# A change to a kernel

A Trainium2 kernel in Tile for eight cores. Each change is traced through the code before it is run; then its result is given, and at the end why.

## The inputs

From the reference program:

~~~python
D_MODEL = 2048
BATCH = 1
SEQ = 512
DEPTH = 1
CHUNK = 64
CONV_WIDTH = D_MODEL
CONV_K = 3
SSM_WIDTH = D_MODEL // 2
SSM_GROUP = 16
SSM_GROUPS = SSM_WIDTH // SSM_GROUP
SSM_STATE = 64
DT_MIN = 0.001
DT_MAX = 0.1
RMS_EPS = 1e-6
_SIZES = (CONV_WIDTH, CONV_WIDTH, CONV_WIDTH, CONV_WIDTH,
          SSM_WIDTH, SSM_WIDTH,
          D_MODEL, D_MODEL)
N_IN = int(sum(_SIZES))
SPLITS = tuple(int(s) for s in np.cumsum(_SIZES)[:-1])
D_MIX = D_MODEL
WIDTH_A = D_MIX // 2
WIDTH_B = D_MIX - WIDTH_A
CHUNK_2 = 128
HEADS_A = 8
DH_A = WIDTH_A // HEADS_A
HEADS_B = 16
DH_B = WIDTH_B // HEADS_B
Q_BLOCK = 128
EPS = 1e-6
SPLIT_SIZES = (WIDTH_A, WIDTH_A, WIDTH_A, WIDTH_B, WIDTH_B, WIDTH_B, WIDTH_B, HEADS_B)
D_IN = sum(SPLIT_SIZES)
_drawn_inputs = setup_float32
def setup_float32(seed=0):
    out = dict(first_inputs(seed))
    for name, value in second_inputs(seed + 1).items():
        if name != "x":
            out[name + "_2"] = value
    return out
def setup_float32(seed=0):
    import zlib
    import numpy as np
    out = dict(_drawn_inputs(seed))
    spreads = {}
    factors = {'norm_g': 5.152,
     'a_re': 64.0,
     'a_im': 64.0,
     'log_dt': 64.0,
     'b_re': 64.0,
     'b_im': 64.0,
     'c_re': 64.0,
     'c_im': 64.0,
     'b_glu': 200.0,
     'b_ada_2': 4.881,
     'ln_v_b_2': 8.0,
     'd_skip': 3.435,
     'w_glu': 4.84,
     'w_out_b': 2.993}
    for name, (base, spread) in spreads.items():
        noise = np.random.default_rng([zlib.crc32(name.encode()), seed]).standard_normal(out[name].shape)
        drawn = base * np.exp(spread * noise) if base else spread * noise
        out[name] = __import__('jax').numpy.asarray(drawn.astype(out[name].dtype))
    for name, factor in factors.items():
        out[name] = (out[name] * factor).astype(out[name].dtype)
    return out
def setup_inputs():
    return {k: jnp.asarray(v).astype(jnp.bfloat16) for k, v in setup_float32(0).items()}
~~~

## The kernel

This version passes the check below. Parts that the changes do not touch are left out, as marked.

~~~python
import math
import numpy as np
import concourse.bass as bass
from concourse import mybir
_AX = ("core_a", "core_b", "hbm")
def input_shard_spec():
    col3 = (None, None, _AX)
    grp = (None, _AX, None)
    return {
        "x": col3, "norm_g": (None, _AX),
        "conv_w": col3, "w_out_a": col3, "w_glu": col3, "w_out_b": col3, "w_o": col3, "w_out_2": col3,
        "a_re": grp, "a_im": grp, "log_dt": (None, _AX),
        "b_re": (None, _AX, None, None), "b_im": (None, _AX, None, None),
        "c_re": (None, _AX, None, None), "c_im": (None, _AX, None, None),
        "d_skip": grp, "b_glu": (None, _AX), "final_g": (_AX,),
        "norm_g_2": (None, _AX), "ln_v_g_2": (None, _AX), "ln_v_b_2": (None, _AX),
        "w_s_2": (None, _AX, None, None), "b_s_2": (None, _AX, None), "b_f_2": (None, _AX),
        "final_g_2": (_AX,),
    }
def kernel(tc, ins, outs):
    nc = tc.nc
    BF, F32 = mybir.dt.bfloat16, mybir.dt.float32
    A = mybir.AluOpType
    ACT = mybir.ActivationFunctionType
    X = mybir.AxisListType.X
    V, S, G, T, SY = nc.vector, nc.scalar, nc.gpsimd, nc.tensor, nc.sync
    out = outs[0]
    GRP = [list(range(8))]
    D, EPS, TWO_PI = 2048, 1e-6, 6.283184
    MAGIC = 12582912.0
# ... lines 31 to 46 left out
    with es:
# ... lines 48 to 53 left out
        ET = mybir.EngineType
        es.enter_context(tc.manual_schedule(engines={ET.PE, ET.DVE, ET.Activation, ET.SP, ET.Pool}))
        def acc(shape, dt=F32):
            return pacc.tile(shape, dt, name="acc", tag="acc")
        def aux(shape, dt=F32):
            return paux.tile(shape, dt, name="aux", tag="aux")
        def sb(shape, dt, name, tag=None, bufs=None):
            kw = {}
            if bufs:
                kw["bufs"] = bufs
            return ap_.tile(shape, dt, name=name, tag=tag or name, **kw)
        def table(name):
            S.preload_act_table_set(name)
        xs = sb([128, 4, 256], BF, "xs", tag="xq")
        SY.dma_start(out=xs[:], in_=ins["x"][0].rearrange("(k p) n -> p k n", p=128))
        cb = cp.tile([128, 448], BF, name="cb")
        S.dma_start(out=cb[:, 0:128], in_=cb_d[:, 0:128])
        gcb = cp.tile([128, 2], BF, name="gcb")
        S.dma_start(out=gcb[:], in_=ins["norm_g"][0].rearrange("(b p) -> p b", p=128))
        pid = SY.partition_id()
        def slab(i):
            return wp.tile([128, 16, 258 if i == 5 else 256], BF, name="w", tag="w%d" % i)
        def wcol(src, off, n):
            return src[0, :, bass.ds(pid * n + off, n)].rearrange("(k p) n -> p k n", p=128)
        def wfull(src):
            return src[0].rearrange("(k p) n -> p k n", p=128)
# ... lines 80 to 85 left out
        prow2 = cp.tile([8, 128], BF, name="prow2")
        SY.dma_start(out=prow2[0:4, :], in_=ins["a_re"][0].rearrange("(q a) p -> q (a p)", a=2))
        SY.dma_start(out=prow2[4:8, :], in_=ins["a_im"][0].rearrange("(q a) p -> q (a p)", a=2))
        ldt = cp.tile([4, 2], BF, name="ldt")
        SY.dma_start(out=ldt[:], in_=ins["log_dt"][0].rearrange("(q a) -> q a", a=2))
        prow = cp.tile([64, 128], BF, name="prow")
# ... lines 92 to 99 left out
        cf = cp.tile([128, 580], F32, name="cf")
        epst = cp.tile([128, 2], F32, name="epst")
# ... lines 102 to 110 left out
        def warm(n):
            for _ in range(n):
                T.matmul(p_wz[:], lhsT=wz[:, 0:128], rhs=wz[:], start=True, stop=True)
# ... lines 114 to 118 left out
        gcol = cp.tile([128, 2], F32, name="gcol")
# ... lines 120 to 122 left out
        hT = gp_.tile([128, 8, 2, 512], BF, name="hT", tag="gA")
        sxg = gp_.tile([128, 8, 4], F32, name="sxg")
        shg = gp_.tile([128, 8, 2], F32, name="shg")
        ybg = gp_.tile([128, 8, 512], BF, name="ybg")
        yag = gp_.tile([128, 8, 2, 512], BF, name="yag", tag="gB")
        yb2g = gp_.tile([128, 8, 512], BF, name="yb2g")
        def bc(cc, i, dst, src, pat):
            cc.remote_dma_broadcast_einops(dst, src, remote_sem=cc.sems[i], repeat=pat)
            cc.wait_inc(cc.sems[i], 16, acquire=[dst])
# ... lines 132 to 148 left out
        bre = cp.tile([128, 4, 16], BF, name="bre")
        bim = cp.tile([128, 4, 16], BF, name="bim")
# ... lines 151 to 156 left out
        def gated_slab(i):
            t = slab(i)
            V.tensor_copy(t[0:1, 0, 0:1], hown[0:1, 1, 511:512])
            return t
# ... lines 161 to 171 left out
        cfb = cp.tile([128, 388], BF, name="cfb")
        SY.dma_start(out=cfb[:], in_=cf_d[:, :])
        cld = cp.tile([128, 2, 2, 64], BF, name="cld")
# ... lines 175 to 181 left out
        def load_ad(s):
            t = slab(0) if s == 2 else gated_slab((4, 6)[s])
            SY.dma_start(out=t[:, :, 0:256], in_=wcol(ins["w_ada_2"], 2048 * s, 256))
            w_ad.append(t)
# ... lines 186 to 194 left out
        bad_bc = cp.tile([128, 256], BF, name="bad_bc")
        SY.dma_start(out=bad_bc[:], in_=ins["b_ada_2"][0, bass.ds(pid * 256 + 4096, 256)].unsqueeze(0).partition_broadcast(128))
        fg_bc = cp.tile([128, 256], BF, name="fg_bc")
        SY.dma_start(out=fg_bc[:], in_=ins["final_g"][:].unsqueeze(0).partition_broadcast(128))
        fg2_bc = cp.tile([128, 256], BF, name="fg2_bc")
        SY.dma_start(out=fg2_bc[:], in_=ins["final_g_2"][:].unsqueeze(0).partition_broadcast(128))
        lnb_bc = cp.tile([128, 128], BF, name="lnb_bc")
        SY.dma_start(out=lnb_bc[:], in_=ins["ln_v_b_2"][:, :].partition_broadcast(128))
        bf_bc = cp.tile([128, 2], BF, name="bf_bc")
        SY.dma_start(out=bf_bc[:], in_=ins["b_f_2"][:, :].partition_broadcast(128))
        wsl = cp.tile([128, 128], BF, name="wsl")
        SY.dma_start(out=wsl[:], in_=ins["w_s_2"][0, 0])
        bsr = cp.tile([1, 128], BF, name="bsr")
# ... lines 208 to 224 left out
        def load_late(src, which):
# ... lines 226 to 238 left out
            else:
                late["w2"] = slab(4)
                V.tensor_copy(late["w2"][0:1, 0, 0:1], src)
                for q in range(2):
                    SY.dma_start(out=late["w2"][:, 8 * q:8 * q + 8, 0:256], in_=wfull(ins["w_out_2"])[:, 8 * q:8 * q + 8])
        def proj(w, coff):
            ps = acc([128, 512])
            for kt in range(16):
                T.matmul(ps[:], lhsT=w[:, kt, coff:coff + 128], rhs=hT[:, kt // 2, kt % 2, :], start=(kt == 0), stop=(kt == 15))
            return ps
        ps_v = [acc([128, 512]) for _ in range(2)]
        def v_piece(c, hh):
            o = slice(256 * hh, 256 * hh + 256)
            for b in range(2):
                for r in range(8):
                    T.matmul(ps_v[b][:, o], lhsT=w_v[:, 2 * r + c, 128 * b:128 * b + 128], rhs=hT[:, r, c, o],
                             start=(r + c + hh == 0), stop=(r + c == 8), skip_group_check=True)
# ... lines 256 to 260 left out
        ldrow = cp.tile([4, 2, 64], BF, name="ldrow")
        V.tensor_copy(ldrow[:], ldt[:].unsqueeze(2).to_broadcast([4, 2, 64]))
        pc = cp.tile([128, 8], F32, name="pc")
# ... lines 264 to 289 left out
        def turns(ap, scr):
            V.tensor_scalar(scr, ap, MAGIC, MAGIC, A.add, A.subtract)
            yield
            V.tensor_tensor(ap, ap, scr, A.subtract)
        def weave(*gens):
            gens = list(gens)
            while gens:
                for g in list(gens):
                    try:
                        next(g)
                    except StopIteration:
                        gens.remove(g)
# ... lines 302 to 322 left out
        def split2(dst, src):
            V.tensor_copy(dst[:, 0], src)
            V.tensor_tensor(dst[:, 1], src, dst[:, 0], A.subtract)
        def bcast_rows(ps, hl, n):
            for k in range(n):
                for w in range(2):
                    T.matmul(ps[:, 128 * k:128 * k + 128], lhsT=hl[:, w, k:k + 1].to_broadcast([128, 128]), rhs=identb,
                             start=(k + w == 0), stop=(w == 1), skip_group_check=True)
        def scales():
            V.tensor_copy(sxs[:, 0], sx[:])
            yield
            V.tensor_tensor(sxs[:, 1], sx[:], sxs[:, 0], A.subtract)
            yield
# ... lines 336 to 422 left out
        qc = cp.tile([128, 34], F32, name="qc")
# ... lines 424 to 433 left out
        def conv(b):
            V.scalar_tensor_tensor(cn[:, b], cv[:, b, 1:513], cwc(1, b), cn[:, b], A.mult, A.add)
            V.scalar_tensor_tensor(cn[:, b], cv[:, b, 2:514], cwc(2, b), cn[:, b], A.mult, A.add)
            G.tensor_tensor(cn[:, b], cn[:, b], rx[:], A.mult)
# ... lines 438 to 453 left out
        for ri in range(2):
# ... lines 455 to 459 left out
            else:
                S.copy(bt[:, ri], p_bt[:])
        ctb = sb([128, 2, 128], BF, "ctb")
        p_ct = aux([128, 2, 128], BF)
        for ri in range(2):
            T.transpose(p_ct[:, ri], cld[:, ri].rearrange("p a b -> p (a b)"), identb)
        V.tensor_copy(ctb[:, 0], p_ct[:, 0])
        V.tensor_scalar(ctb[:, 1], p_ct[:, 1], -1.0, None, A.mult)
        ps_z = proj(w_uz, 128)
        zth = sb([128, 512], BF, "zth", tag="sgz", bufs=2)
# ... lines 470 to 479 left out
        ctm = sb([128, 2, 128], F32, "ctm")
        G.tensor_tensor(ctm[:], ctb[:], glm.unsqueeze(1).to_broadcast([128, 2, 128]), A.mult)
        cow = sb([128, 2, 4, 16], F32, "cow")
        ctv = ctm[:].rearrange("p r (g a c) -> p r g a c", g=4, a=2)
# ... lines 484 to 507 left out
        for hh in range(2):
            p_k = aux([128, 4, 128])
            for t in range(4):
                for ri in range(2):
                    T.matmul(p_k[:, t], lhsT=bazf[:, 4 * hh + t, ri], rhs=ctb[:, ri], start=(ri == 0), stop=(ri == 1))
            S.copy(kl[:, 4 * hh:4 * hh + 4], p_k[:])
        G.tensor_scalar(dg0[:], identf, qc[:, 32:33], None, A.mult)
# ... lines 515 to 520 left out
        def ada_mv(s):
            for b in range(2):
                for kt in range(16):
                    T.matmul(p_m[:, 2 * s + b:2 * s + b + 1], lhsT=w_ad[s][:, kt, 128 * b:128 * b + 128], rhs=cndb[:, kt:kt + 1],
                             start=(kt == 0), stop=(kt == 15), skip_group_check=True)
# ... lines 526 to 546 left out
        def za(b):
            ps = proj(w_za, 128 * b)
            zt = sb([128, 512], BF, "zt", tag="sgz", bufs=2)
            zr = sb([128, 512], F32, "zr", tag=("zr1", "zr0")[b])
            V.tensor_tensor(zr[:], ps[:], rx[:], A.mult)
            S.activation(zt[:], zr[:], ACT.Tanh, scale=0.5)
            zp = sb([128, 512], BF, "zp", tag=("yb2", "sgl")[b])
            V.scalar_tensor_tensor(zp[:], zt[:], 1.0, zr[:], A.add, A.mult)
            V.tensor_tensor(ya[:, b], zp[:], cn[:, b], A.mult)
            bc(cc, 4 + b, yag[:, :, b], ya[:, b], "R p t -> S p R t")
# ... lines 557 to 576 left out
        def sgate(dst, w, b):
            ps = proj(w, 128 * b)
            zr = sb([128, 512], F32, "zr", tag=("zr1", "zr0")[b])
            V.tensor_tensor(zr[:], ps[:], rx[:], A.mult)
            S.activation(dst[:, b], zr[:], ACT.Tanh, scale=0.5)
# ... lines 582 to 606 left out
        mg = gp_.tile([128, 2, 2, 8, 256], BF, name="mg", tag="gA")
        h2g = gp_.tile([128, 2, 2, 8, 258], BF, name="h2g")
        stg = gp_.tile([128, 2, 8, 4], F32, name="stg")
# ... lines 610 to 636 left out
        FB = ((w_qk, 0), (w_qk, 128), (late["ug"], 0), (late["ug"], 128))
# ... lines 638 to 645 left out
        def shift_a():
            p_s = aux([128, 4])
            for i, o in enumerate((0, 130)):
                for kt in range(16):
                    T.matmul(p_s[:, i:i + 1], lhsT=w_nv[:, kt, o:o + 128], rhs=sht[:, kt:kt + 1], start=(kt == 0), stop=(kt == 15))
            for kt in range(16):
                T.matmul(p_s[:, 2:4], lhsT=sht[:, kt:kt + 1].to_broadcast([128, 128]), rhs=w_nv[:, kt, 128:130], start=(kt == 0), stop=(kt == 15))
            split2(shl, p_s[:, 0:2])
            V.tensor_tensor(shb[:, 128:130], p_s[:, 2:4], bf_bc[:], A.add)
        def shift_b():
            p_sh = aux([128, 256])
            bcast_rows(p_sh, shl, 2)
            S.copy(shb[:, 0:128], p_sh[:, 0:128])
            S.copy(shb[:, 130:258], p_sh[:, 128:256])
# ... lines 660 to 662 left out
        def w_o(h, b):
            tk = slice(256 * h, 256 * h + 256)
            ps = acc([128, 256])
            for k in range(2):
                for r in range(8):
                    T.matmul(ps[:], lhsT=w_wo[:, 2 * r + k, 128 * b:128 * b + 128], rhs=mg[:, h, k, r],
                             start=(r + k == 0), stop=(r + k == 8))
            V.scalar_tensor_tensor(x1[b][:, tk], ps[:], 0.5, xotf[:, b, tk], A.mult, A.add)
            V.tensor_scalar(h2o[:, h, b], x1[b][:, tk], coef[:, b:b + 1], None, A.mult)
            bc(cc, 4 + 2 * h + b, h2g[:, h, b, :, 0:256], h2o[:, h, b], "R p t -> S p R t")
            S.activation(sqs[h][:, 0, b], x1[b][:, tk], ACT.Square)
            S.activation(sqs[h][:, 1, b], x1[b][:, tk], ACT.Square, scale=qc[:, 16 + b:17 + b])
        def w_o_stats(h):
            p_st = aux([128, 4])
            for t in range(2):
                for q in range(2):
                    for b in range(2):
                        T.matmul(p_st[:, 2 * t + q:2 * t + q + 1], lhsT=sqs[h][:, q, b, 128 * t:128 * t + 128], rhs=onesb[:, 0:1],
                                 start=(b == 0), stop=(b == 1))
            sto = sb([128, 4], F32, "sto", bufs=2)
            V.tensor_copy(sto[:], p_st[:])
            bc(cc, 8 + h, stg[:, h], sto[:], "R p s -> S p R s")
# ... lines 685 to 687 left out
        FB = FB + ((late["g2"], 0),)
# ... lines 689 to 692 left out
        w_o(1, 1)
        load_late(h2o[0:1, 1, 1, 0:1], "w2")
        w_w2 = late["w2"]
        rs1 = sb([128, 2, 2, 2], F32, "rs1")
        rb = sb([128, 512], F32, "rb", tag="rx")
# ... lines 698 to 704 left out
        I32 = mybir.dt.int32
        def rsq(x, shape, E, n=3):
            y = sb(shape, F32, "rsy", bufs=2)
            u = sb(shape, F32, "rsu", bufs=2)
            E.tensor_scalar(y[:].bitcast(I32), x.bitcast(I32), -0.5, float(0x5F3759DF), A.mult, A.add)
            yield
            for it in range(n):
                E.tensor_tensor(u[:], y[:], y[:], A.mult)
                yield
                if E is V:
                    V.scalar_tensor_tensor(u[:], u[:], -0.5, x, A.mult, A.mult)
                    yield
                    V.scalar_tensor_tensor(x if it == n - 1 else y[:], u[:], 1.5, y[:], A.add, A.mult)
                    yield
                else:
                    E.tensor_tensor(u[:], u[:], x, A.mult)
                    E.tensor_scalar(u[:], u[:], -0.5, 1.5, A.mult, A.add)
                    E.tensor_tensor(x if it == n - 1 else y[:], u[:], y[:], A.mult)
        R1 = lambda tb: rs1[:, tb // 2, tb % 2, 0:1]
        RR = lambda tb: rs1[:, tb // 2, tb % 2, 1:2]
        dgs = {}
        def stats(h):
# ... lines 727 to 735 left out
            yield
            yield from rsq(q, [128, 2, 2], V)
            dg = sb([128, 2, 2], BF, "dg", bufs=2)
            V.tensor_copy(dg[:, 0], q[:, :, 1])
# ... lines 740 to 742 left out
        def stats2(h):
            p_r = aux([128, 256])
            bcast_rows(p_r, dgs[h], 2)
            S.copy(rb[:, 256 * h:256 * h + 256], p_r[:])
        lst = [sb([128, 2, 2], F32, "lst", bufs=2) for _ in range(2)]
        gvs = [sb([128, 2, 128], F32, "gv_", tag=("vs", "cv")[h]) for h in range(2)]
        tvs = [sb([128, 2, 130], F32, "tv", bufs=2) for h in range(2)]
        def nv_mm(h, t):
            ps = acc([128, 258])
            for k in range(2):
                for r in range(8):
                    T.matmul(ps[:], lhsT=h2g[:, h, k, r, 128 * t:128 * t + 128], rhs=w_nv[:, 2 * r + k],
                             start=(r + k == 0), stop=(r + k == 8))
            return ps
        def nv_ev(h, t, ps):
            tb = 2 * h + t
            tv, gv_ = tvs[h], gvs[h]
            V.scalar_tensor_tensor(tv[:, t], ps[:, 0:130], RR(tb), shb[:, 0:130], A.mult, A.add)
            V.scalar_tensor_tensor(vn[:, tb], ps[:, 130:258], RR(tb), shb[:, 130:258], A.mult, A.add)
            S.activation(gv_[:, t], tv[:, t, 0:128], ACT.Gelu, accum_out=lst[h][:, t, 0:1])
            sj = sb([128, 128], BF, "sj", tag="ctb")
            S.activation(sj[:], gv_[:, t], ACT.Square, accum_out=lst[h][:, t, 1:2])
            if t == 1:
                bc(cc, h, lng[:, h], lst[h][:].rearrange("p t s -> p (t s)"), "R p s -> S p R s")
        def fm_mm(h, i):
            w, o = FB[i]
            n = 256 if h else 257
            ps = acc([128, n])
            for k in range(2):
                for r in range(8):
                    T.matmul(ps[:], lhsT=w[:, 2 * r + k, o:o + 128], rhs=h2g[:, h, k, r, 0:n], start=(r + k == 0), stop=(r + k == 8))
            if h == 0:
                V.tensor_copy(bfm[:, i:i + 1], ps[:, 256:257])
                if i == 0:
                    V.tensor_scalar(bfm[:, 5:6], ps[:, 256:257], -0.125, None, A.mult)
                if i > 2:
                    V.tensor_scalar(bfh[:, i:i + 1], ps[:, 256:257], 0.5, None, A.mult)
            return ps
        def fm_t(h, i, ps):
            t = sb([128, 256], F32, "fmt", tag=("ut", "sp", "sgl")[i % 3])
            V.tensor_tensor(t[:], ps[:, 0:256], rb[:, 256 * h:256 * h + 256], A.mult)
            return t
        def q_ev(h, ps):
            t = fm_t(h, 0, ps)
            for hd in range(2):
                hs = slice(64 * hd, 64 * hd + 64)
                S.activation(qz[hs, hd, 256 * h:256 * h + 256], t[hs], ACT.Identity, scale=-0.125, bias=bfm[hs, 5:6])
        def k_ev(h, ps):
            t = fm_t(h, 1, ps)
            S.activation(kt_[:, 256 * h:256 * h + 256], t[:], ACT.Identity, bias=bfm[:, 1:2])
        quads = [sb([128, 4, 256], F32, "quad", tag=("um", "xq")[h]) for h in range(2)]
        yos = [sb([128, 2, 256], BF, "yo", tag=("yb2", "zbs")[h]) for h in range(2)]
        def u_ev(h, ps):
            t = fm_t(h, 2, ps)
            S.activation(quads[h][:, 0], t[:], ACT.Gelu, bias=bfm[:, 2:3])
        def ga1(h, ps):
            t = fm_t(h, 3, ps)
            S.activation(quads[h][:, 1], t[:], ACT.Tanh, scale=0.5, bias=bfh[:, 3:4])
            return t
        def ga2(h, t):
            qd = quads[h]
            V.tensor_scalar(qd[:, 2], t[:], bfm[:, 3:4], None, A.add)
            V.scalar_tensor_tensor(qd[:, 2], qd[:, 1], 1.0, qd[:, 2], A.add, A.mult)
            V.tensor_tensor(qd[:, 0], qd[:, 0], qd[:, 2], A.mult)
        def gb1(h, ps):
            qd = quads[h]
            t = fm_t(h, 4, ps)
            S.activation(qd[:, 1], t[:], ACT.Tanh, scale=0.5, bias=bfh[:, 4:5])
            return t
        def gb2(h, t):
            qd = quads[h]
            V.tensor_scalar(qd[:, 3], t[:], bfm[:, 4:5], None, A.add)
            V.scalar_tensor_tensor(qd[:, 3], qd[:, 1], 1.0, qd[:, 3], A.add, A.mult)
        mns, vls, mus, mxs = {}, {}, {}, {}
        def forget_a(h):
            zf = tvs[h][:, :, 128:130]
            mn = sb([128, 2, 2], F32, "mn", bufs=2)
            V.scalar_tensor_tensor(mn[:], zf, -1.0, zf, A.mult, A.min)
            S.activation(mn[:], mn[:], ACT.Exp)
            S.activation(mn[:], mn[:], ACT.Ln, bias=epst[:, 1:2])
            V.tensor_scalar(zf, zf, 0.0, None, A.min)
            mns[h] = mn
        def forget_m(h):
            zf, mn = tvs[h][:, :, 128:130], mns[h]
            V.tensor_tensor(mn[:], zf, mn[:], A.subtract)
            mh = sb([128, 2, 2, 2], BF, "mh", bufs=2)
            V.tensor_copy(mh[:, 0], mn[:])
            V.tensor_tensor(mh[:, 1], mn[:], mh[:, 0], A.subtract)
            mns[h] = mh
        def forget_b(h):
            mh = mns[h]
            p_f = aux([128, 2, 256])
            for hd in range(2):
                lh = lambda w, t: mh[:, w, t, hd:hd + 1].to_broadcast([128, 128])
                for w in range(2):
                    T.matmul(p_f[:, hd, 0:128], lhsT=lh(w, 0), rhs=cfb[:, 0:128], start=(w == 0), stop=(w == 1))
                for w in range(2):
                    T.matmul(p_f[:, hd, 128:256], lhsT=lh(w, 0), rhs=onesb, start=(w == 0), stop=False)
                    T.matmul(p_f[:, hd, 128:256], lhsT=lh(w, 1), rhs=cfb[:, 0:128], start=False, stop=(w == 1))
            if h == 0:
                S.copy(nf[:, :, 0:256], p_f[:])
            else:
                for hd in range(2):
                    S.activation(nf[:, hd, 256:512], p_f[:, hd], ACT.Identity, bias=nf[:, hd, 255:256])
        def sgu(h, E):
            ls = sb([128, 2, 2], F32, "ls", bufs=2)
            V.tensor_reduce(ls[:].rearrange("p t s -> p (t s)"), lng[:, h].rearrange("p r s -> p s r"), X, A.add)
            yield
            mu = sb([128, 2], F32, "mu", bufs=2)
            E.tensor_scalar(mu[:], ls[:, :, 0], 1.0 / 1024, None, A.mult)
            yield
            vr = sb([128, 2], F32, "vr", bufs=2)
            E.tensor_tensor(vr[:], mu[:], mu[:], A.mult)
            yield
            E.tensor_scalar(ls[:, :, 1], ls[:, :, 1], 1.0 / 1024, None, A.mult)
            E.tensor_tensor(vr[:], ls[:, :, 1], vr[:], A.subtract)
            yield
            E.tensor_scalar(vr[:], vr[:], 0.0, EPS, A.max, A.add)
            yield
            yield from rsq(vr[:], [128, 2], E)
            mus[h] = (mu, vr)
        def sgu_v(h):
            mu, vr = mus[h]
            vls[h] = []
            for t in range(2):
                vl = sb([128, 128], BF, "vl", bufs=2)
                V.tensor_scalar(vl[:], gvs[h][:, t], mu[:, t:t + 1], vr[:, t:t + 1], A.subtract, A.mult)
                vls[h].append(vl)
        def sgu2(h):
            ps = aux([128, 256])
            for t in range(2):
                T.matmul(ps[:, 128 * t:128 * t + 128], lhsT=vls[h][t][:], rhs=wt[:], start=True, stop=True)
            mx_ = sb([128, 2, 128], F32, "mx_")
            V.scalar_tensor_tensor(mx_[:], ps[:].rearrange("p (t c) -> p t c", t=2), lg5[:],
                                   btl[:].unsqueeze(1).to_broadcast([128, 2, 128]), A.mult, A.add)
            mxs[h] = mx_
        def sgu3(h):
            mx_ = mxs[h]
            V.tensor_tensor(yos[h][:, 0], mx_[:].rearrange("p t c -> p (t c)"), quads[h][:, 0], A.mult)
            bc(cc, 2 + 2 * h, yg[:, h, 0], yos[h][:, 0], "R p t -> S p R t")
        prs, sms, ons = {}, {}, {}
        def att_l(qb):
            K = 128 * (qb + 1)
            prs[qb] = sb([128, 2, 512], BF, "pr", tag=("t4a", "hown")[qb % 2])
            sms[qb] = sb([128, 4], F32, "sm", bufs=2)
            for hd in range(2):
                hs = slice(64 * hd, 64 * hd + 64)
                ps = acc([128, 512])
                T.matmul(ps[:, 0:K], lhsT=qz[:, hd, 128 * qb:128 * qb + 128], rhs=kt_[:, 0:K], start=True, stop=False, skip_group_check=True)
                T.matmul(ps[:, K - 128:K], lhsT=identb, rhs=cmask, start=False, stop=True, skip_group_check=True)
                lg = sb([128, 512], F32, "lg", tag=("ang", "trg")[hd])
                mx = sms[qb][:, hd:hd + 1]
                sm = sms[qb][:, 2 + hd:3 + hd]
                V.tensor_tensor_reduce(lg[:, 0:K], ps[:, 0:K], nf[:, hd, 0:K], 1.0, 3.0e38, A.add, A.min, mx)
                S.activation(prs[qb][:, hd, 0:K], lg[:, 0:K], ACT.Exp, scale=-1.0, bias=mx, accum_out=sm)
        ptl = {}
        def att_t(qb):
            ptl[qb] = []
            V.reciprocal(sms[qb][:, 2:4], sms[qb][:, 2:4])
            for hd in range(2):
                pt = aux([128, 4, 128], BF)
                for kb in range(qb + 1):
                    T.transpose(pt[:, kb], prs[qb][:, hd, 128 * kb:128 * kb + 128], identb)
                pts = sb([128, 4, 128], BF, "pts", tag=("kl", "rho")[hd])
                (S.copy if hd and qb > 1 else V.tensor_copy)(pts[:, 0:qb + 1], pt[:, 0:qb + 1])
                ptl[qb].append(pts)
        def att_v(qb):
            on = sb([128, 128], BF, "on", bufs=2)
            po = aux([128, 128])
            for hd in range(2):
                hs = slice(64 * hd, 64 * hd + 64)
                for kb in range(qb + 1):
                    T.matmul(po[:, hs], lhsT=ptl[qb][hd][:, kb], rhs=vn[:, kb, hs], start=(kb == 0), stop=(kb == qb))
            V.scalar_tensor_tensor(on[:].rearrange("p (h d) -> p h d", h=2), po[:].rearrange("p (h d) -> p h d", h=2), 0.5,
                                   sms[qb][:, 2:4].unsqueeze(2).to_broadcast([128, 2, 64]), A.mult, A.mult)
            ons[qb] = on
        def att_f(qb):
            h, t = qb // 2, qb % 2
            o = slice(128 * t, 128 * t + 128)
            p_o = aux([128, 128], BF)
            T.transpose(p_o[:], ons[qb][:], identb)
            V.tensor_tensor(yos[h][:, 1, o], p_o[:], quads[h][:, 3, o], A.mult)
            bc(cc, (3, 14, 5, 15)[qb], yg[:, h, 1, :, o], yos[h][:, 1, o], "R p t -> S p R t")
        pfin = {}
        def w2(tb, a):
            h, t = tb // 2, tb % 2
            first = tb not in pfin
            if first:
                pfin[tb] = acc([128, 256])
            for r in range(8):
                T.matmul(pfin[tb][:], lhsT=yg[:, h, a, r, 128 * t:128 * t + 128], rhs=w_w2[:, 8 * a + r, 0:256],
                         start=(first and r == 0), stop=(not first and r == 7))
        def run(g):
            for _ in g:
                pass
        pays, sos, oos = {}, {}, {}
        def final_a(tb):
            ps = pfin[tb]
            x2 = sb([128, 256], F32, "x2", tag="sgz", bufs=2)
            V.tensor_tensor(x2[:], ps[:], x1n[:, tb], A.add)
            pay = sb([128, 256], BF, "pay", bufs=2)
            sj2 = sb([128, 256], BF, "sj2", tag="mx_")
            ps2 = sb([128, 1], F32, "ps2", bufs=2)
            S.activation(sj2[:], x2[:], ACT.Square, accum_out=ps2[:])
            V.tensor_tensor(pay[:], x2[:], fg2_bc[:], A.mult)
            pays[tb] = (pay, ps2)
        def final_b(tb):
            pay, ps2 = pays[tb]
            bc(cc, 10 + tb, osg[:, tb], ps2[:], "R p c -> S p (R c)")
            bc(cc, 6 + tb, og[:, tb], pay[:], "R p c -> S p R c")
        def final(tb):
            final_a(tb)
            final_b(tb)
        def out_scale(tb):
            so = sb([128, 1], F32, "so", bufs=2)
            V.tensor_reduce(so[:], osg[:, tb], X, A.add)
            if tb == 0:
                G.tensor_scalar(so[:], so[:], 1.0 / D, EPS, A.mult, A.add)
                run(rsq(so[:], [128, 1], G))
            else:
                S.activation(so[:], so[:], ACT.Ln, scale=1.0 / D, bias=epsc)
                S.activation(so[:], so[:], ACT.Exp, scale=-0.5)
            sos[tb] = so
        def out_part(tb, q, E):
            if tb not in oos:
                oos[tb] = sb([128, 8, 256], BF, "oo", tag=("um", "bt", "xq", "baz")[tb])
            oo, so = oos[tb], sos[tb]
            if E is V:
                V.tensor_scalar(oo[:, 4 * q:4 * q + 4], og[:, tb, 4 * q:4 * q + 4], so[:], None, A.mult)
            else:
                S.activation(oo[:, 4 * q:4 * q + 4], og[:, tb, 4 * q:4 * q + 4], ACT.Copy, scale=so[:])
            SY.dma_start(out=out[0, 128 * tb:128 * tb + 128, 1024 * q:1024 * q + 1024],
                         in_=oo[:, 4 * q:4 * q + 4].rearrange("p r c -> p (r c)"))
        def gate_w2(i):
            G.tensor_tensor(w_w2[:, 2 * i:2 * i + 2, 0:256], w_w2[:, 2 * i:2 * i + 2, 0:256],
                            gate[:].unsqueeze(1).to_broadcast([128, 2, 256]), A.mult)
        def resid(tb):
            p_xn = aux([128, 256])
            for b in range(2):
                T.transpose(p_xn[:, 128 * b:128 * b + 128], x1[b][:, 128 * tb:128 * tb + 128], identf)
            S.activation(x1n[:, tb], p_xn[:], ACT.Copy, scale=R1(tb))
            G.tensor_tensor(x1n[:, tb], x1n[:, tb], fg_bc[:], A.mult)
        table("gelu_and_others")
        run(stats(0))
        ps0 = nv_mm(0, 0)
        w_o_stats(1)
        _ctx.close()
        yg = gp_.tile([128, 2, 2, 8, 256], BF, name="yg", tag="gB")
        og = gp_.tile([128, 4, 8, 256], BF, name="og", tag="gA")
        osg = gp_.tile([128, 4, 8], F32, name="osg")
        lng = gp_.tile([128, 2, 8, 4], F32, name="lng")
        cc = _ctx.enter_context(tc.collective(replica_groups=GRP, shared_outs=[yg[:], og[:], osg[:], lng[:]], sems=16))
        nv_ev(0, 0, ps0)
        nv_ev(0, 1, nv_mm(0, 1))
        psu = fm_mm(0, 2)
        stats2(0)
        u_ev(0, psu)
        table("natural_log_exp_and_others")
        forget_a(0)
        table("exp_and_others")
        psq = fm_mm(0, 0)
        gate_w2(0)
        gate_w2(1)
        forget_m(0)
        q_ev(0, psq)
        psk = fm_mm(0, 1)
        k_ev(0, psk)
        weave(stats(1), sgu(0, V))
        sgu_v(0)
        for i in range(2, 8):
            gate_w2(i)
        psa = fm_mm(0, 3)
        forget_b(0)
        ga2(0, ga1(0, psa))
        psb = fm_mm(0, 4)
        stats2(1)
        att_l(0)
        gb2(0, gb1(0, psb))
        psn = nv_mm(1, 0)
        sgu2(0)
        sgu3(0)
        att_l(1)
        att_t(0)
        psn1 = nv_mm(1, 1)
        resid(0)
        resid(1)
        att_v(0)
        table("gelu_and_others")
        nv_ev(1, 0, psn)
        psu = fm_mm(1, 2)
        nv_ev(1, 1, psn1)
        att_t(1)
        att_f(0)
        u_ev(1, psu)
        table("natural_log_exp_and_others")
        forget_a(1)
        table("exp_and_others")
        psq = fm_mm(1, 0)
        run(sgu(1, G))
        att_v(1)
        q_ev(1, psq)
        forget_m(1)
        psk = fm_mm(1, 1)
        att_f(1)
        k_ev(1, psk)
        forget_b(1)
        resid(2)
        resid(3)
        w2(0, 0)
        w2(0, 1)
        final(0)
        psa = fm_mm(1, 3)
        sgu_v(1)
        sgu2(1)
        ta_ = ga1(1, psa)
        att_l(3)
        att_l(2)
        out_scale(0)
        psb = fm_mm(1, 4)
        att_t(3)
        ga2(1, ta_)
        sgu3(1)
        gb2(1, gb1(1, psb))
        out_part(0, 0, V)
        w2(1, 0)
        att_v(3)
        att_t(2)
        out_part(0, 1, S)
        table("natural_log_exp_and_others")
        w2(1, 1)
        att_f(3)
        att_v(2)
        final_a(1)
        w2(2, 0)
        att_f(2)
        final_b(1)
        w2(3, 0)
        w2(3, 1)
        final(3)
        w2(2, 1)
        final(2)
        out_scale(1)
        out_part(1, 0, V)
        out_part(1, 1, V)
        out_scale(3)
        out_part(3, 0, V)
        out_part(3, 1, V)
        out_scale(2)
        out_part(2, 0, V)
        out_part(2, 1, S)
        _ctx.close()
~~~

## The check

Each version is built for the chip and then run in the instruction-level simulator with its race detector on. The run must end, and the outputs must be finite and agree with the reference within bounds. A version can fail by a data race, a semaphore race, a deadlock, NaN or inf, wrong values, a read of memory that it has not written, or a refusal by the build. The simulator fills memory that was never written with NaN and refuses most reads of bytes that still belong to an earlier tile. Tile gives a tile its slot at its first write; tiles of one tag take their slots in the order in which the code first writes them, while other ready work may be reordered; a deadlock over slots is found when the kernel is built.

## Change 1, to the kernel above

~~~diff
--- before.py
+++ after.py
@@ -958,7 +958,7 @@
             V.tensor_reduce(so[:], osg[:, tb], X, A.add)
             if tb == 0:
                 G.tensor_scalar(so[:], so[:], 1.0 / D, EPS, A.mult, A.add)
-                run(rsq(so[:], [128, 1], G))
+                run(rsq(so[:], [128, 1], G, 2))
             else:
                 S.activation(so[:], so[:], ACT.Ln, scale=1.0 / D, bias=epsc)
                 S.activation(so[:], so[:], ACT.Exp, scale=-0.5)
@@ -1049,33 +1049,34 @@
         resid(2)
         resid(3)
         w2(0, 0)
+        sgu_v(1)
         w2(0, 1)
+        sgu2(1)
+        att_l(3)
         final(0)
-        psa = fm_mm(1, 3)
-        sgu_v(1)
-        sgu2(1)
-        ta_ = ga1(1, psa)
-        att_l(3)
         att_l(2)
         out_scale(0)
-        psb = fm_mm(1, 4)
+        psa = fm_mm(1, 3)
+        ta_ = ga1(1, psa)
         att_t(3)
         ga2(1, ta_)
         sgu3(1)
-        gb2(1, gb1(1, psb))
+        psb = fm_mm(1, 4)
+        att_v(3)
+        tb_ = gb1(1, psb)
+        att_t(2)
+        gb2(1, tb_)
+        w2(1, 0)
+        att_f(3)
+        att_v(2)
+        w2(1, 1)
+        final_a(1)
+        att_f(2)
+        final_b(1)
         out_part(0, 0, V)
-        w2(1, 0)
-        att_v(3)
-        att_t(2)
         out_part(0, 1, S)
         table("natural_log_exp_and_others")
-        w2(1, 1)
-        att_f(3)
-        att_v(2)
-        final_a(1)
         w2(2, 0)
-        att_f(2)
-        final_b(1)
         w2(3, 0)
         w2(3, 1)
         final(3)
~~~

### Trace

1. Hunks in order.
 - `run(rsq(so[:], [128, 1], G, 2))`: two Newton rounds instead of three; tags `rsy`, `rsu`, `so`, on GpSimd.
 - `sgu_v(1)` moves between `w2(0, 0)` and `w2(0, 1)`: tag `vl`, tiles `gvs[1]`, `mus[1]`.
 - `sgu2(1)` and `att_l(3)` move ahead of `final(0)`: an aux bank, tag `mx_`, two acc banks, tags `hown`, `sm`, `ang`, `trg`.
 - `fm_mm(1, 3)` and `ga1` move behind `att_l(2)` and `out_scale(0)`: an acc bank, tag `ut`.
 - `fm_mm(1, 4)`, `att_v(3)`, `gb1`, `att_t(2)`, `gb2` are interleaved: tags `sp`, `kl`, `rho`, `on`.
 - `out_part(0, ...)` moves behind `final_b(1)`: tag `um`, plus the output DMA.

2. Newton count. With `n=2` on G, `it` is 0 then 1. Round 0 writes `y`, and round 1 writes `x` because `it == n - 1`. So `so` still receives the result. The magic start has about 3.4% error; one round leaves about 1.8e-3 and two about 5e-6. The later `pay` product is bf16, so this shortening is invisible in value.

3. `sgu_v(1)` early: are its inputs ready? `run(sgu(1, G))` sits well above and sets `mus[1]`; `nv_ev(1, 0)` and `nv_ev(1, 1)` wrote `gvs[1]`. Tag `vl` has `bufs=2`, and `sgu2(0)` already consumed the earlier pair. This closes.

4. PSUM acc ring. `pfin[0]` is opened in `w2(0, 0)`, and `att_l(3)` takes two more tiles before `final_a(0)` reads `pfin[0]`. Each attention tile is emptied by `V.tensor_tensor_reduce` at once. Three tiles after an open one already occur in the first part: `psn`, then two from `att_l(1)`, then `psn1`. The ring therefore does not bind here.

5. Attention tags. `prs[3]` uses `hown`, freed by `att_t(1)`; `prs[2]` uses `t4a`, freed by `att_t(0)`. `sms[0]` and `sms[1]` were last read in `att_v(0)` and `att_v(1)`, both earlier. `kl` and `rho` go to `att_t(3)`, are read by `att_v(3)`, and only then go to `att_t(2)`. Each owner finishes before its successor.

6. `quads[1][:, 1]`: does `gb1` overwrite it before `ga2` reads? The order is `ga1`, `att_t(3)`, `ga2(1, ta_)`, `sgu3(1)`, then `gb1`. The read comes first, and Tile orders the write behind it.

7. Tag `mx_`: who holds it when `final(0)` runs? `sgu2` makes `mx_ = sb([128, 2, 128], F32, "mx_")`, with tag `mx_` and no `bufs`. `final_a` makes `sj2 = sb([128, 256], BF, "sj2", tag="mx_")`, also without `bufs`. Before the change, the sequence of owners was `sj2` of `final(0)`, `mx_` of `sgu2(1)`, its reader `sgu3(1)`, then `sj2` of `final_a(1)`. After it, `sgu2(1)` writes `mx_` first, `final(0)` wants `sj2` next, and `sgu3(1)` reads `mx_` only much later.

8. How many slots has the tag? The pool default is on left-out lines. The code asks for `bufs=2` wherever two must live, and spells out separate tags elsewhere, such as `("zr1", "zr0")[b]` and `("ang", "trg")[hd]`. That is consistent with a default of one slot, so one slot is taken.

9. Following the wait with one slot. `S.activation(sj2[:], x2[:], ACT.Square, ...)` is the first write of `sj2`, and it needs `mx_` of half 1 released. The release needs `V.tensor_tensor(yos[h][:, 0], mx_[:]..., quads[h][:, 0], A.mult)` in `sgu3(1)`. `manual_schedule` names all five engines, so each follows the written order. On VectorE, `sgu3(1)` stands behind `ga2(1, ta_)`, which reads `qd[:, 1]`. That is written by the ScalarE Tanh in `ga1(1, psa)`, issued after the blocked Square. ScalarE follows its written order too, so Tanh cannot pass the Square.

10. The circle is: Square of `sj2` waits for `sgu3(1)`; `sgu3(1)` waits for `ga2`; `ga2` waits for Tanh; Tanh waits behind Square. There is also a shorter link, since `att_l(2)` needs ScalarE's Exp before `att_t(2)`. No engine can break it.

11. The rest. `out_part(0, ...)` uses `um`, whose old owner `quads[0]` was last read in `att_f(1)`. `out_scale(0)` still precedes it. The Tanh of `gb1` still comes before the switch to `natural_log_exp_and_others`. These places hold.

12. Weighing: the only fault is the slot circle on `mx_`, which holds on every schedule if the tag has one slot. A default of two would dissolve it, and that line is left out. The forecast is a deadlock over slots, found when the kernel is built.

Verdict before the run: it deadlocks (chance of passing: 8 in 100).

### Result

The version deadlocked.

~~~text
concourse.bass_interp.DeadlockException: Deadlock detected!
Tile sj2_2044 (needed by I-2046, InstActivation from kernel.py::946) is waiting for a slot of tag 'mx_' of pool 'act' (bufs=1); all of that tag's slots are held by mx__2025.
If the tiles on a line above must be live at the same time, raise bufs= for their tag or give some of them another tag.
Core 0, ins I-2048, InstRemoteDMABroadcastHostgenTriggerAnt from kernel.py::130 deadlocked waiting for instruction I-2046, InstActivation from kernel.py::946 to complete in instruction I-2048
Core 0, ins I-2049, InstRemoteWaitInc from kernel.py::131 deadlocked waiting for instruction I-2048, InstRemoteDMABroadcastHostgenTriggerAnt from kernel.py::130 to complete in instruction I-2049
Core 0, ins I-2050, InstRemoteDMABroadcastHostgenTriggerAnt from kernel.py::130 deadlocked waiting for instruction I-2049, InstRemoteWaitInc from kernel.py::131 to start in instruction I-2050
Core 0, ins I-2051, InstRemoteWaitInc from kernel.py::131 deadlocked waiting for instruction I-2050, InstRemoteDMABroadcastHostgenTriggerAnt from kernel.py::130 to complete in instruction I-2051
Core 0, ins I-2059, InstActivation from kernel.py::897 deadlocked waiting for instruction I-2046, InstActivation from kernel.py::946 to start in instruction I-2059
Core 0, ins I-2065, InstActivation from kernel.py::897 deadlocked waiting for instruction I-2059, InstActivation from kernel.py::897 to start in instruction I-2065
Core 0, ins I-2067, InstTensorReduce from kernel.py::958 deadlocked waiting for instruction I-2049, InstRemoteWaitInc from kernel.py::131 to complete in instruction I-2067
Core 0, ins I-2068, InstTensorScalarPtr from kernel.py::960 deadlocked waiting for instruction I-2067, InstTensorReduce from kernel.py::958 to complete in instruction I-2068
Core 0, ins I-2068, InstTensorScalarPtr from kernel.py::960 deadlocked waiting for instruction I-2051, InstRemoteWaitInc from kernel.py::131 to start in
~~~

## Trying a fix

Steps 9 and 10 found this: `sj2_2044`, needed by I-2046 at line 946, waits for tag `mx_` of pool `act` (bufs=1), held by `mx__2025`. The scratch needs a slot free of `sgu3(1)`; `ctb` serves, its last `sj` being dead. The message is cut after I-2068.

~~~diff
--- before.py
+++ after.py
@@ -942,5 +942,5 @@
             V.tensor_tensor(x2[:], ps[:], x1n[:, tb], A.add)
             pay = sb([128, 256], BF, "pay", bufs=2)
-            sj2 = sb([128, 256], BF, "sj2", tag="mx_")
+            sj2 = sb([128, 256], BF, "sj2", tag="ctb")
             ps2 = sb([128, 1], F32, "ps2", bufs=2)
             S.activation(sj2[:], x2[:], ACT.Square, accum_out=ps2[:])
~~~

Each `sj2` now follows the `sj` of `nv_ev(1, 1)` or an earlier `sj2`, all written by ScalarE and never read, so the Square no longer needs `sgu3(1)`. The `ctb` tile already takes 512 bytes per partition, exactly what `sj2` needs, so no space is added. A second fault in the moved order, likely in the unprinted number of PSUM slots, is the main remaining risk, and looks small. Chance of passing: 90 in 100.

The patched version passed the check.

The run passed, which confirms that taking `sj2` off `mx_` ends the deadlock and that the moved order hides no second fault that the check finds; the patched version was not run on a chip. That `ctb` was free relied on printed users, with some lines left out. The patch cures the fault and gives up no part of the change. Raising `bufs=` for `mx_` is untried, and would need 1,024 more bytes per partition, which the kernel's SBUF pools do not leave free.

## Why change 1 failed

The deciding rule: a tile waits while all slots of its tag are held, as the message shows, and Tile releases a slot only when every access to its holder has finished. The original kernel was protected by order: `final(0)` stood before `sgu2(1)`, and `sgu3(1)` before `final_a(1)`.

The trace left out one path. On VectorE `sgu3(1)` also stands behind the reduce of `out_scale(0)`, which reads `osg` and so waits for the broadcast of `ps2`, written by the blocked Square.

On a chip. The build stops while the instructions are being ordered, so no program exists and nothing reaches a chip.

The trace in hindsight. The forecast of the trace was right, by the right cause. Steps 7 and 9 decided it.

Step 8 guessed one slot because the pool default is left out; the message prints `bufs=1`, settling the doubt in step 12.

Step 2 is false in "The later `pay` product is bf16": `pay` is written in `final_a(0)`, before `so`; `so` multiplies `og` into the bf16 `oo`.

Step 10 is false in "There is also a shorter link, since `att_l(2)` needs ScalarE's Exp before `att_t(2)`": `att_t(2)` stands after `sgu3(1)`, so it holds nothing in the circle. The shorter link is the reduce in `out_scale(0)`, which the trace missed.

The circle followed in step 9 and named in step 10 holds by written order, but the printed part of the message does not show it. The patched version passed, which agrees with it.

To carry over. When a call is moved, list every tile sharing a tag with the tiles it writes, and check that no other first write on that tag now falls between the write and its last reader. If one does and the slots run out, follow each engine's written order, where `manual_schedule` pins it as here, and the data and slot waits between engines, broadcasts included, to see whether that reader needs anything that stands behind the blocked write. If it does, and no other slot of the tag comes free, it is a deadlock.
